# A change to a kernel

A Trainium2 kernel in Tile. Each change is traced through the code before it is run; then its result is given, and at the end why.

## The inputs

From the reference program:

~~~python
D_MODEL = 1024
BATCH = 1
SEQ = 1024
DEPTH = 1
D_MIX = D_MODEL
D_CONV = D_MIX // 2
CONV_GROUPS = 8
D_GLA = D_MIX - D_CONV
GLA_HEADS = 4
HEAD_V = D_GLA // GLA_HEADS
HEAD_K = HEAD_V // 2
D_GLA_K = GLA_HEADS * HEAD_K
GATE_RANK = 16
GATE_NORMALIZER = 16.0
CHUNK = 64
D_FF = 2816
CONV_WIDTH = 3
EPS = 1e-6
SPLIT_SIZES = (D_CONV, D_CONV, D_CONV,
               D_GLA_K, D_GLA_K, D_GLA, D_GLA,
               GATE_RANK, GATE_RANK)
D_IN = sum(SPLIT_SIZES)
kernel_name = "hybrid_shortconv_gla_convffn_encoder"
_drawn_inputs = setup_inputs
def setup_inputs(seed: int = 0) -> dict:
    key = jax.random.key(seed)
    ks = jax.random.split(key, 20)
    f32 = jnp.float32
    nrm = lambda k, shape, scale: jax.random.normal(k, shape, f32) * scale
    gain = lambda k, shape: 1.0 + 0.05 * jax.random.normal(k, shape, f32)
    return {
        "x": jax.random.normal(ks[0], (BATCH, SEQ, D_MODEL), f32),
        "norm_mix_pre": gain(ks[1], (DEPTH, D_MODEL)),
        "norm_mix_post": gain(ks[2], (DEPTH, D_MODEL)),
        "norm_ffn_pre": gain(ks[3], (DEPTH, D_MODEL)),
        "norm_ffn_post": gain(ks[4], (DEPTH, D_MODEL)),
        "w_in": nrm(ks[5], (DEPTH, D_MODEL, D_IN), D_MODEL ** -0.5),
        "conv_a": nrm(ks[6], (DEPTH, CONV_WIDTH, D_CONV), CONV_WIDTH ** -0.5),
        "gate_up_fwd": nrm(ks[7], (DEPTH, GATE_RANK, D_GLA_K), GATE_RANK ** -0.5),
        "gate_bias_fwd": nrm(ks[8], (DEPTH, D_GLA_K), 0.1),
        "gate_up_bwd": nrm(ks[9], (DEPTH, GATE_RANK, D_GLA_K), GATE_RANK ** -0.5),
        "gate_bias_bwd": nrm(ks[10], (DEPTH, D_GLA_K), 0.1),
        "gla_head_norm": gain(ks[11], (DEPTH, HEAD_V)),
        "w_out": nrm(ks[12], (DEPTH, D_MIX, D_MODEL), D_MIX ** -0.5),
        "w_up": nrm(ks[13], (DEPTH, D_MODEL, 2 * D_FF), D_MODEL ** -0.5),
        "conv_ffn": nrm(ks[14], (DEPTH, CONV_WIDTH, 2 * D_FF), CONV_WIDTH ** -0.5),
        "w_down": nrm(ks[15], (DEPTH, D_FF, D_MODEL), D_FF ** -0.5),
    }
def setup_inputs(seed=0):
    import zlib
    import numpy as np
    out = dict(_drawn_inputs(seed))
    spreads = {}
    factors = {'gate_bias_fwd': 4.621, 'gate_bias_bwd': 4.306}
    for name, (base, spread) in spreads.items():
        noise = np.random.default_rng([zlib.crc32(name.encode()), seed]).standard_normal(out[name].shape)
        drawn = base * np.exp(spread * noise) if base else spread * noise
        out[name] = jnp.asarray(drawn.astype(out[name].dtype))
    for name, factor in factors.items():
        out[name] = (out[name] * factor).astype(out[name].dtype)
    return out
~~~

## The kernel

This version passes the check below.

~~~python
from contextlib import ExitStack
import concourse.bass as bass
import concourse.tile as tile
from concourse import mybir
from concourse.masks import make_identity
from concourse._compat import with_exitstack
F32 = mybir.dt.float32
F32R = mybir.dt.float32r
I32 = mybir.dt.int32
AF = mybir.ActivationFunctionType
ALU = mybir.AluOpType
PSUM = bass.MemoryType.PSUM
DRAM = bass.MemoryType.DRAM
P = 128
D = 1024
L = 1024
KT = D // P
NT = L // P
HALF = 512
HEADS = 4
DK = 64
DV = 128
CH = 64
NC = L // CH
RANK = 16
FF = 2816
NFC = FF // P
EPS = 1e-6
O_GB, O_GC, O_GV, O_Q, O_K, O_V, O_GO, O_LR = 0, 512, 1024, 1536, 1792, 2048, 2560, 3072
VR = 544
VH = VR // 2
NQ = NFC // 2
@with_exitstack
def kernel_body(
    ctx: ExitStack,
    tc: tile.TileContext,
    x: bass.AP,
    norm_mix_pre: bass.AP,
    norm_mix_post: bass.AP,
    norm_ffn_pre: bass.AP,
    norm_ffn_post: bass.AP,
    w_in: bass.AP,
    conv_a: bass.AP,
    gate_up_fwd: bass.AP,
    gate_bias_fwd: bass.AP,
    gate_up_bwd: bass.AP,
    gate_bias_bwd: bass.AP,
    gla_head_norm: bass.AP,
    w_out: bass.AP,
    w_up: bass.AP,
    conv_ffn: bass.AP,
    w_down: bass.AP,
    out: bass.AP,
):
    nc = tc.nc
    x = x[0]
    out = out[0]
    w_in = w_in[0].rearrange("(k p) n -> p k n", p=P)
    w_out = w_out[0]
    w_up = w_up[0].rearrange("(k p) n -> p k n", p=P)
    w_down = w_down[0]
    cpool = ctx.enter_context(tc.tile_pool(name="cpool", bufs=1))
    actp = ctx.enter_context(tc.tile_pool(name="actp", bufs=4))
    ypool = ctx.enter_context(tc.tile_pool(name="ypool", bufs=8))
    wpool = ctx.enter_context(tc.tile_pool(name="wpool", bufs=6))
    rawp = ctx.enter_context(tc.tile_pool(name="rawp", bufs=3))
    psp = ctx.enter_context(tc.tile_pool(name="psp", bufs=4, space=PSUM))
    dramp = ctx.enter_context(tc.tile_pool(name="dramp", bufs=8, space=DRAM))
    def ps_tile(name):
        return psp.tile([P, 1024], F32, tag="ps", name=name)
    def act_tile(name):
        return actp.tile([P, KT, HALF], F32R, tag="act", name=name)
    ident = cpool.tile([P, P], F32, tag="ident", name="ident")
    make_identity(nc, ident)
    eps = cpool.tile([P, 1], F32, tag="eps", name="eps")
    nc.vector.memset(eps, EPS)
    small = ctx.enter_context(tc.tile_pool(name="small", bufs=4))
    pinned = [False]
    def keep(ins):
        return tc.keep_in_program_order(ins) if pinned[0] else ins
    def rstd_of(ss, width, rest=None):
        n = ss.shape[1]
        v = small.tile([P, n], F32, tag=f"rv{n}", name="rv")
        a = small.tile([P, n], F32, tag=f"rs{n}", name="rs")
        t = small.tile([P, n], F32, tag=f"rt{n}", name="rt")
        bias = eps[:, 0:1] if rest is None else rest
        keep(nc.scalar.activation(a, ss, AF.Ln, bias=bias, scale=1.0 / width))
        keep(nc.vector.tensor_scalar(v, ss, 1.0 / width, bias, op0=ALU.mult, op1=ALU.add))
        keep(nc.scalar.activation(a, a, AF.Exp, scale=-0.5))
        if n == 1:
            keep(nc.vector.scalar_tensor_tensor(t, a, v[:, 0:1], a, op0=ALU.mult, op1=ALU.mult))
        else:
            nc.vector.tensor_mul(t, a, a)
            nc.vector.tensor_mul(t, t, v)
        keep(nc.vector.tensor_scalar(t, t, -0.5, 1.5, op0=ALU.mult, op1=ALU.add))
        keep(nc.vector.tensor_mul(a, a, t))
        return a
    def gain_tile(pool, g, name, bufs):
        t = pool.tile([P, D], F32, tag=name, name=name, bufs=bufs)
        nc.sync.dma_start(out=t, in_=g[0:1, :].broadcast_to([P, D]))
        return t
    def split_weight(raw, shape, name, pool=None, tag="w"):
        pool = pool or wpool
        hi = pool.tile(shape, F32R, tag=tag, name=name + "h")
        lo = pool.tile(shape, F32R, tag=tag, name=name + "l")
        nc.scalar.copy(hi, raw)
        nc.vector.tensor_sub(lo, raw, hi.bitcast(F32))
        return hi, lo
    def load_cols(pieces, name):
        n = sum(w for _, _, w in pieces)
        raw = rawp.tile([P, KT, n], F32, tag="raw", name=name + "r")
        o = 0
        for src, c0, w in pieces:
            nc.sync.dma_start(out=raw[:, :, o : o + w], in_=src[:, :, c0 : c0 + w])
            o += w
        return split_weight(raw, [P, KT, n], name)
    def act_table(name):
        tc.keep_in_program_order(nc.scalar.preload_act_table_set(name))
    def feature_chunk_halves(w, act, name, apart=False):
        wh, wl = w
        ps = ps_tile(name)
        for hf in range(2):
            if apart and hf:
                ps = ps_tile(name + "b")
            o = ps[:, hf * HALF : (hf + 1) * HALF]
            xh, xl = act[hf]
            for k in range(KT):
                keep(nc.tensor.matmul(o, wh[:, k, :], xh[:, k, :], start=(k == 0), stop=False))
                keep(nc.tensor.matmul(o, wh[:, k, :], xl[:, k, :], start=False, stop=False))
                keep(nc.tensor.matmul(o, wl[:, k, :], xh[:, k, :], start=False, stop=(k == KT - 1)))
                if k == KT // 2 - 1:
                    yield
            yield ps
    between = []
    def feature_chunk(w, act, name):
        wh, wl = w
        ps = ps_tile(name)
        o = [ps[:, hf * HALF : (hf + 1) * HALF] for hf in range(2)]
        for k in range(KT):
            for a, wt in ((0, wh), (1, wh), (0, wl)):
                for hf in range(2):
                    nc.tensor.matmul(o[hf], wt[:, k, :], act[hf][a][:, k, :], start=(k == 0 and wt is wh and a == 0),
                                     stop=(k == KT - 1 and wt is wl))
            if between:
                between.pop(0)()
        return ps
    def transpose_steps(h, act, t, name, parts=1):
        hi, lo = act[t // 4]
        sl = slice((t % 4) * P, (t % 4 + 1) * P)
        pieces = []
        for i in range(parts):
            ks = slice(i * KT // parts, (i + 1) * KT // parts)
            ps = ps_tile(f"{name}_{i}")[:, 0 : D // parts].rearrange("p (k t) -> p k t", t=P)
            for k in range(ks.start, ks.stop):
                keep(nc.tensor.transpose(ps[:, k - ks.start, :], h[:, k * P : (k + 1) * P], ident))
            pieces.append((ks, ps))
        yield
        for ks, ps in pieces:
            keep(nc.scalar.copy(hi[:, ks, sl], ps))
        yield
        for ks, ps in pieces:
            keep(nc.vector.tensor_sub(lo[:, ks, sl], ps, hi[:, ks, sl].bitcast(F32)))
    def transpose_split(h, act, t, name, parts=1):
        for _ in transpose_steps(h, act, t, name, parts):
            pass
    hT = [(act_tile(f"hTh{i}"), act_tile(f"hTl{i}")) for i in range(2)]
    mix = ExitStack()
    gp = mix.enter_context(tc.tile_pool(name="gp", bufs=1))
    V = [gp.tile([P, HEADS * DV], F32, tag=f"V{t}", name=f"V{t}") for t in range(NT)]
    lrT = gp.tile([96, L], F32R, tag="lrT", name="lrT")
    NPB = 21
    prm = cpool.tile([P, P + NPB], F32, tag="prm", name="prm")
    act_table("natural_log_exp_and_others")
    with ExitStack() as n1:
        np_ = n1.enter_context(tc.tile_pool(name="np", bufs=2))
        xts = [np_.tile([P, D], F32, tag="x", name=f"x{t}", bufs=4) for t in range(NT)]
        lr96 = np_.tile([P, NT, 96], F32R, tag="lr96", name="lr96", bufs=1)
        def load_x(t):
            nc.sync.dma_start(out=xts[t], in_=x[t * P : (t + 1) * P, :])
        def load_vr(i):
            pool = rawp if i < 3 else np_
            raw = pool.tile([P, 2, VR], F32, tag="raw", name=f"vr{i}r", bufs=3 if i < 3 else 1)
            nc.sync.dma_start(out=raw[:, :, 0:512], in_=w_in[:, 2 * i : 2 * i + 2, O_V : O_V + 512])
            nc.sync.dma_start(out=raw[:, :, 512:VR], in_=w_in[:, 2 * i : 2 * i + 2, O_LR : O_LR + 32])
            return raw
        load_x(0)
        g1 = gain_tile(np_, norm_mix_pre, "g1", 1)
        vraw = [load_vr(0), load_vr(1)]
        load_x(1)
        vraw += [load_vr(2), load_vr(3)]
        load_x(2)
        load_x(3)
        hs = [None] * NT
        def vr_tiles(i):
            pool = wpool if i < 3 else np_
            return [pool.tile([P, 2, VR], F32R, tag="w", name=f"vr{i}{c}") for c in "hl"]
        vrw = [vr_tiles(i) for i in range(4)]
        def split_hi(i):
            keep(nc.scalar.copy(vrw[i][0], vraw[i]))
        def split_lo(i):
            keep(nc.vector.tensor_sub(vrw[i][1], vraw[i], vrw[i][0].bitcast(F32)))
        def norm_stats(t):
            hs[t] = h = np_.tile([P, D], F32, tag="h", name=f"h{t}")
            ss = small.tile([P, 1], F32, tag="ss", name=f"ss{t}")
            keep(nc.scalar.activation(h, xts[t], AF.Square, accum_out=ss))
            return rstd_of(ss, D)
        def norm_scale(t, rs, parts=1):
            for i in range(parts):
                r = slice(i * D // parts, (i + 1) * D // parts)
                keep(nc.vector.scalar_tensor_tensor(hs[t][:, r], xts[t][:, r], rs[:, 0:1], g1[:, r],
                                                    op0=ALU.mult, op1=ALU.mult))
        def proj_v(t, order):
            ps = ps_tile(f"pv{t}")
            th, tl = hT[t // 4]
            sl = slice((t % 4) * P, (t % 4 + 1) * P)
            for j, (k, i) in enumerate(order):
                wh, wl = vrw[k // 2]
                a, w = ((th, wh), (tl, wh), (th, wl))[i]
                for n in range(2):
                    keep(nc.tensor.matmul(ps[:, n * 512 : n * 512 + VH], a[:, k, sl],
                                          w[:, k % 2, n * VH : (n + 1) * VH],
                                          start=(j == 0), stop=(j == 3 * KT - 1)))
                yield
            nc.scalar.copy(V[t][:, 0:VH], ps[:, 0:VH])
            nc.scalar.copy(V[t][:, VH:512], ps[:, 512 : 512 + 512 - VH])
            lr = ps[:, 512 + 512 - VH : 512 + VH]
            z = lr96[:, t, :]
            nc.vector.tensor_copy(z[:, 0:32], lr)
            nc.vector.tensor_sub(z[:, 32:64], lr, z[:, 0:32].bitcast(F32))
            nc.vector.tensor_copy(z[:, 64:96], z[:, 0:32].bitcast(F32))
        def take(it, n):
            for _ in range(n):
                next(it, None)
        pinned[0] = True
        rs = norm_stats(0)
        norm_scale(0, rs, 2)
        split_hi(0)
        split_lo(0)
        transpose_split(hs[0], hT, 0, "tx0", 2)
        split_hi(1)
        split_lo(1)
        norm_scale(1, norm_stats(1))
        split_hi(2)
        order = [(0, 0), (1, 0), (0, 2), (1, 2), (2, 0), (3, 0), (0, 1), (1, 1), (2, 1), (3, 1), (2, 2), (3, 2)]
        order += [(k, i) for ks in ((4, 5), (6, 7)) for i in (0, 1) for k in ks] + [(k, 2) for k in range(4, KT)]
        pv = proj_v(0, order)
        take(pv, 16)
        ht = transpose_steps(hs[1], hT, 1, "tx1")
        take(ht, 1)
        split_hi(3)
        split_lo(2)
        take(ht, 1)
        split_lo(3)
        take(ht, 1)
        norm_scale(2, norm_stats(2))
        take(pv, 9)
        order = [(k, i) for i in (0, 2, 1) for k in range(KT)]
        for t in range(1, NT):
            pv = proj_v(t, order)
            if t == 1:
                take(pv, 12)
            if t + 2 < NT:
                norm_scale(t + 2, norm_stats(t + 2))
            if t + 1 < NT:
                transpose_split(hs[t + 1], hT, t + 1, f"tx{t + 1}")
            if t + 3 < NT:
                load_x(t + 3)
            take(pv, 25)
            if t == 2:
                pinned[0] = False
        stk = np_.tile([P, 2, P], F32, tag="stk", name="stk", bufs=1)
        cf = conv_ffn[0].rearrange("t (r p) -> (t r) p", p=P)
        nc.sync.dma_start(out=stk[:, 0, :], in_=cf[0:P, :])
        nc.sync.dma_start(out=stk[0:4, 1, :], in_=cf[P : P + 4, :])
        nc.sync.dma_start(out=stk[4:16, 1, :], in_=conv_a[0].rearrange("t (r p) -> (t r) p", p=P))
        nc.sync.dma_start(out=stk[16:17, 1, :], in_=gla_head_norm[0:1, :])
        nc.sync.dma_start(out=stk[17:21, 1, 0:DK], in_=gate_bias_fwd[0].rearrange("(h p) -> h p", p=DK))
        nc.sync.dma_start(out=stk[17:21, 1, DK:P], in_=gate_bias_bwd[0].rearrange("(h p) -> h p", p=DK))
        pp = ps_tile("pprm")
        nc.tensor.transpose(pp[:, 0:P], stk[:, 0, :], ident)
        nc.tensor.transpose(pp[:, P : P + NPB], stk[0:NPB, 1, :], ident[0:NPB, 0:NPB])
        nc.vector.tensor_copy(prm, pp[:, 0 : P + NPB])
        pt = ps_tile("plr")
        for t in range(NT):
            nc.tensor.transpose(pt[0:96, t * P : (t + 1) * P], lr96[:, t, :].bitcast(F32), ident)
        nc.vector.tensor_copy(lrT, pt[0:96, :])
    def ffn_tap(t, r):
        return prm[:, t * 44 + r : t * 44 + r + 1]
    def conv_tap(t, r):
        return prm[:, 132 + t * 4 + r : 132 + t * 4 + r + 1]
    g_head = prm[:, 144:145]
    def gate_bias(h):
        return prm[:, 145 + h : 146 + h]
    up_raw = gp.tile([32, HEADS, P], F32, tag="upraw", name="upraw")
    up96 = gp.tile([96, HEADS, P], F32R, tag="up96", name="up96")
    nc.gpsimd.memset(up_raw, 0.0)
    nc.sync.dma_start(out=up_raw[0:RANK, :, 0:DK], in_=gate_up_fwd[0].rearrange("r (h d) -> r h d", d=DK))
    nc.sync.dma_start(out=up_raw[RANK : 2 * RANK, :, DK:P], in_=gate_up_bwd[0].rearrange("r (h d) -> r h d", d=DK))
    nc.vector.tensor_copy(up96[0:32], up_raw)
    nc.vector.tensor_copy(up96[32:64], up_raw)
    nc.vector.tensor_sub(up96[64:96], up_raw, up96[0:32].bitcast(F32))
    mask = gp.tile([P, 2, CH], I32, tag="mask", name="mask")
    rst = gp.tile([P, NC, CH], F32, tag="rst", name="rst")
    rstv = rst.rearrange("p c i -> p (c i)")
    Am = gp.tile([P, 2, HALF], F32, tag="Am", name="Am")
    mtmp = Am.rearrange("p a i -> p (a i)")[:, 0 : 2 * CH].rearrange("p (a i) -> p a i", a=2)
    nc.gpsimd.memset(mtmp, 1.0)
    for hf in range(2):
        r = slice(hf * CH, (hf + 1) * CH)
        nc.gpsimd.affine_select(out=mtmp[r, 0, :], in_=mtmp[r, 0, :], pattern=[[1, CH]], base=0,
                                channel_multiplier=-1, compare_op=ALU.is_ge, fill=0.0)
        nc.gpsimd.affine_select(out=mtmp[r, 1, :], in_=mtmp[r, 1, :], pattern=[[-1, CH]], base=0,
                                channel_multiplier=1, compare_op=ALU.is_ge, fill=0.0)
    nc.vector.tensor_copy(mask, mtmp)
    nc.gpsimd.memset(rst, 1.0)
    nc.gpsimd.memset(rst[0:DK, :, 0:1], 0.0)
    nc.gpsimd.memset(rst[DK:P, :, CH - 1 : CH], 0.0)
    nc.gpsimd.memset(Am, 0.0)
    mp = mix.enter_context(tc.tile_pool(name="mp", bufs=1))
    def unit(tag, name, dt=F32, bufs=1):
        return mp.tile([P, L], dt, tag=tag, name=name, bufs=bufs)
    yT = [None] * KT
    def gla_head(h):
        w = load_cols([(w_in, O_Q + h * DK, DK), (w_in, O_K + h * DK, DK)], f"qk{h}")
        ps = feature_chunk(w, hT, f"pqk{h}")
        qd = unit("qd", f"qd{h}", bufs=2)
        kd = unit("kd", f"kd{h}")
        nc.scalar.activation(qd[0:DK], ps[0:DK], AF.Copy, scale=DK ** -0.5)
        nc.scalar.activation(qd[DK:P], ps[0:DK], AF.Copy, scale=DK ** -0.5)
        nc.vector.tensor_copy(kd[0:DK], ps[DK:P])
        nc.scalar.copy(kd[DK:P], ps[DK:P])
        yield
        pg = ps_tile(f"pg{h}")
        for hf in range(2):
            nc.tensor.matmul(pg[:, hf * HALF : (hf + 1) * HALF], up96[:, h, :], lrT[:, hf * HALF : (hf + 1) * HALF],
                             start=True, stop=True)
        m = unit("m", f"m{h}")
        cum = unit("cum", f"cum{h}")
        nc.scalar.activation(cum, pg, AF.Abs, bias=gate_bias(h))
        nc.vector.tensor_scalar(m, pg, gate_bias(h), 0.0, op0=ALU.add, op1=ALU.min)
        nc.scalar.activation(cum, cum, AF.Exp, scale=-1.0)
        nc.scalar.activation(cum, cum, AF.Ln, bias=1.0)
        nc.vector.tensor_sub(m, m, cum)
        nc.vector.tensor_tensor_scan(cum[0:DK], rstv[0:DK], m[0:DK], 0.0, op0=ALU.mult, op1=ALU.add)
        nc.vector.tensor_tensor_scan(cum[DK:P, ::-1], rstv[DK:P, ::-1], m[DK:P, ::-1], 0.0, op0=ALU.mult, op1=ALU.add)
        cl = small.tile([P, NC], F32, tag="cl", name=f"cl{h}")
        dec = small.tile([P, NC], F32, tag="dec", name=f"dec{h}")
        cumv = cum.rearrange("p (c i) -> p c i", i=CH)
        nc.vector.tensor_copy(cl[0:DK], cumv[0:DK, :, CH - 1])
        nc.vector.tensor_copy(cl[DK:P], cumv[DK:P, :, 0])
        s = 1.0 / 16.0
        nc.scalar.activation(dec, cl, AF.Exp, scale=s)
        kin = unit("kin", f"kin{h}")
        nc.scalar.activation(m, cum, AF.Exp, scale=s)
        nc.scalar.activation(kin, cum, AF.Exp, scale=-s)
        nc.vector.tensor_sub(cumv, cl.unsqueeze(2).to_broadcast([P, NC, CH]), cumv)
        nc.scalar.activation(cum, cum, AF.Exp, scale=s)
        nc.vector.tensor_mul(qd, qd, m)
        nc.vector.tensor_mul(kin, kin, kd)
        nc.vector.tensor_mul(cum, cum, kd)
        yield
        pk = ps_tile(f"pko{h}")
        for t in range(NT):
            nc.tensor.transpose(pk[:, t * P : (t + 1) * P], cum[:, t * P : (t + 1) * P], ident)
        koT = unit("koT", f"koT{h}")
        nc.scalar.copy(koT, pk)
        A = mp.tile([P, HALF], F32, tag="A", name=f"A{h}")
        S = mp.tile([P, NC, DV], F32, tag="S", name=f"S{h}")
        nc.gpsimd.memset(S[0:DK, 0, :], 0.0)
        nc.gpsimd.memset(S[DK:P, NC - 1, :], 0.0)
        tiles = {}
        def scores(i):
            if i == 0:
                tiles["sc"] = ps_tile(f"sc{h}")
            sc = tiles["sc"]
            for c in range(4 * i, 4 * i + 4):
                r = slice((c % 2) * CH, (c % 2 + 1) * CH)
                tk = slice(c * CH, (c + 1) * CH)
                for d in range(2):
                    dr = slice(d * DK, (d + 1) * DK)
                    o0 = d * HALF + (c // 2) * CH
                    nc.tensor.matmul(sc[r, o0 : o0 + CH], kin[dr, tk], qd[dr, tk], start=True, stop=True)
            if i == 3:
                for d in range(2):
                    nc.vector.copy_predicated(
                        Am[:, d, :].rearrange("p (c i) -> p c i", i=CH),
                        mask[:, d : d + 1, :].to_broadcast([P, NC // 2, CH]),
                        sc[:, d * HALF : (d + 1) * HALF].rearrange("p (c i) -> p c i", i=CH))
                nc.vector.tensor_add(A, Am[:, 0, :], Am[:, 1, :])
        def states(i):
            b = i // 2
            if i % 2 == 0:
                tiles["kv"] = ps_tile(f"kv{h}_{b}")
            kv = tiles["kv"]
            for c8 in range(4 * (i % 2), 4 * (i % 2) + 4):
                t = b * 4 + c8 // 2
                par = c8 % 2
                r = slice(par * CH, (par + 1) * CH)
                o0 = par * HALF + (c8 // 2) * DV
                nc.tensor.matmul(kv[:, o0 : o0 + DV], koT[r, t * P : (t + 1) * P], V[t][r, h * DV : (h + 1) * DV],
                                 start=True, stop=True)
            if i % 2 == 0:
                return
            kvv = kv.rearrange("p (a i d) -> p a i d", a=2, d=DV)
            for par in range(2):
                lo_c = b * 8 + par
                n = 4 if lo_c + 6 + 1 <= NC - 1 else 3
                nc.scalar.copy(S[0:DK, lo_c + 1 : lo_c + 1 + 2 * n - 1 : 2, :], kvv[0:DK, par, 0:n, :])
                i0 = 1 if lo_c == 0 else 0
                c0 = lo_c + 2 * i0
                n = 4 - i0
                nc.scalar.copy(S[DK:P, c0 - 1 : c0 - 1 + 2 * n - 1 : 2, :], kvv[DK:P, par, i0:4, :])
            if b == 1:
                scan()
        def step_f(c):
            nc.vector.scalar_tensor_tensor(S[0:DK, c + 1, :], S[0:DK, c, :], dec[0:DK, c : c + 1], S[0:DK, c + 1, :],
                                           op0=ALU.mult, op1=ALU.add)
        def step_b(c):
            nc.vector.scalar_tensor_tensor(S[DK:P, c - 1, :], S[DK:P, c, :], dec[DK:P, c : c + 1], S[DK:P, c - 1, :],
                                           op0=ALU.mult, op1=ALU.add)
        def scan():
            for c in range(1, 8):
                step_f(c)
            for i in range(8, 15):
                step_b(NC + 6 - i)
                step_f(i)
            for c in range(7, 0, -1):
                step_b(c)
        for step, i in ((scores, 0), (states, 0), (states, 1), (states, 2), (states, 3), (scores, 1), (scores, 2), (scores, 3)):
            between.append(lambda step=step, i=i: step(i))
        yield
        po = ps_tile(f"po{h}")
        for c in range(NC):
            par = c % 2
            r = slice(par * CH, (par + 1) * CH)
            t = c // 2
            o = po[r, t * DV : (t + 1) * DV]
            nc.tensor.matmul(o, qd[:, c * CH : (c + 1) * CH], S[:, c, :], start=True, stop=False)
            nc.tensor.matmul(o, A[r, t * CH : (t + 1) * CH], V[t][r, h * DV : (h + 1) * DV], start=False, stop=True)
        on = unit("sq", f"on{h}")
        ov = on.rearrange("p (t d) -> p t d", d=DV)
        nc.scalar.activation(on, po, AF.Square)
        ss = small.tile([P, NT], F32, tag="ssh", name=f"ssh{h}")
        nc.vector.reduce_sum(out=ss, in_=ov, axis=mybir.AxisListType.X)
        rs = rstd_of(ss, DV)
        nc.vector.tensor_mul(ov, po.rearrange("p (t d) -> p t d", d=DV), rs.unsqueeze(2).to_broadcast([P, NT, DV]))
        yield
        pt = ps_tile(f"pot{h}")
        for t in range(NT):
            nc.tensor.transpose(pt[:, t * P : (t + 1) * P], on[:, t * P : (t + 1) * P], ident)
        nc.vector.scalar_tensor_tensor(yT[4 + h], pt, g_head, yT[4 + h], op0=ALU.mult, op1=ALU.mult)
    def swish_gate(h):
        w = load_cols([(w_in, O_GO + h * P, P)], f"go{h}")
        ps = feature_chunk(w, hT, f"pgo{h}")
        yT[4 + h] = ypool.tile([P, L], F32, tag="y", name=f"yT{4 + h}")
        nc.scalar.activation(yT[4 + h], ps, AF.Silu)
    def conv_tile(j, last):
        w = load_cols([(w_in, O_GC + j * P, P)], f"gc{j}")
        ps = feature_chunk(w, hT, f"pgc{j}")
        c = unit("cc", f"c{j}")
        nc.scalar.copy(c, ps)
        yield
        w = load_cols([(w_in, O_GV + j * P, P)], f"gv{j}")
        ps = feature_chunk(w, hT, f"pgv{j}")
        nc.vector.tensor_mul(c, c, ps)
        u = unit("cu", f"u{j}")
        nc.scalar.activation(u, c, AF.Copy, scale=conv_tap(1, j))
        nc.vector.scalar_tensor_tensor(u[:, 1:L], c[:, 0 : L - 1], conv_tap(0, j), u[:, 1:L], op0=ALU.mult, op1=ALU.add)
        nc.vector.scalar_tensor_tensor(u[:, 0 : L - 1], c[:, 1:L], conv_tap(2, j), u[:, 0 : L - 1],
                                       op0=ALU.mult, op1=ALU.add)
        yield
        w = load_cols([(w_in, O_GB + j * P, P)], f"gb{j}")
        yT[j] = ypool.tile([P, L], F32, tag="y", name=f"yT{j}")
        if last:
            pinned[0] = True
            for i, ps in enumerate(feature_chunk_halves(w, hT, f"pgb{j}", True)):
                if i % 2:
                    r = slice(i // 2 * HALF, (i // 2 + 1) * HALF)
                    nc.vector.tensor_mul(yT[j][:, r], u[:, r], ps[:, r])
            pinned[0] = False
        else:
            nc.vector.tensor_mul(yT[j], u, feature_chunk(w, hT, f"pgb{j}"))
    def conv_steps():
        for j in range(4):
            yield from conv_tile(j, j == 3)
            yield
    fill = conv_steps()
    gla = [gla_head(h) for h in range(HEADS)]
    for h in range(HEADS):
        swish_gate(h)
    act_table("natural_log_exp_and_others")
    next(gla[0])
    next(gla[0])
    next(fill)
    next(gla[1])
    for h in range(HEADS):
        next(gla[h])
        next(fill)
        if h + 1 < HEADS:
            next(gla[h + 1])
        next(fill)
        next(gla[h])
        if h + 2 < HEADS:
            next(gla[h + 2])
        else:
            next(fill, None)
        next(gla[h], None)
    for _ in fill:
        pass
    mix.close()
    ffn = ctx.enter_context(ExitStack())
    act2 = ffn.enter_context(tc.tile_pool(name="act2", bufs=3))
    w2p = ffn.enter_context(tc.tile_pool(name="w2p", bufs=4))
    def act2_tile(name, shape=(P, KT, HALF)):
        return act2.tile(list(shape), F32R, tag="act2", name=name)
    def split(hi, lo, src):
        nc.scalar.copy(hi, src)
        nc.vector.tensor_sub(lo, src, hi.bitcast(F32))
    korder = [4, 5, 6, 7, 0, 1, 2, 3]
    wo_h = [act2_tile(f"woh{g}", (P, 4, D)) for g in range(2)]
    wo_l = act2_tile("wol0", (P, 4, D))
    wo = {}
    for i, k in enumerate(korder):
        raw = rawp.tile([P, D], F32, tag="raw", name=f"wo{k}r")
        nc.sync.dma_start(out=raw, in_=w_out[k * P : (k + 1) * P, :])
        lo = wo_l[:, i, :] if i < 4 else w2p.tile([P, D], F32R, tag="w", name=f"wol{k}")
        wo[k] = (wo_h[i // 4][:, i % 4, :], lo)
        split(*wo[k], raw)
    yS = [(act_tile(f"yh{i}"), act_tile(f"yl{i}")) for i in range(2)]
    def split_y(hf):
        for k in korder:
            split(yS[hf][0][:, k, :], yS[hf][1][:, k, :], yT[k][:, hf * HALF : (hf + 1) * HALF])
    x2d = [dramp.tile([P, D], F32, tag="x2d", name=f"x2d{t}") for t in range(NT)]
    ep = ExitStack()
    op = ep.enter_context(tc.tile_pool(name="op", bufs=2))
    gpost = gain_tile(op, norm_mix_post, "gpost", 1)
    g2 = gain_tile(op, norm_ffn_pre, "g2", 1)
    hn = [None] * NT
    def row_tile(name):
        return ypool.tile([P, D], F32, tag="y", name=name)
    def w_out_tile(t):
        xt = op.tile([P, D], F32, tag="xr", name=f"xr{t}")
        nc.sync.dma_start(out=xt, in_=x[t * P : (t + 1) * P, :])
        ps = ps_tile(f"pw{t}")
        yh, yl = yS[t // 4]
        sl = slice((t % 4) * P, (t % 4 + 1) * P)
        for i, k in enumerate(korder):
            wh, wl = wo[k]
            for q, (a, w) in enumerate(((yh, wh), (yh, wl), (yl, wh))):
                for n in range(2):
                    ins = nc.tensor.matmul(ps[:, n * HALF : (n + 1) * HALF], a[:, k, sl], w[:, n * HALF : (n + 1) * HALF],
                                           start=(i == 0 and q == 0), stop=(i == KT - 1 and q == 2))
                    if t == 0:
                        tc.keep_in_program_order(ins)
        tmp = row_tile(f"tmp{t}")
        hn[t] = tmp
        ss = small.tile([P, 1], F32, tag="ss", name=f"ssy{t}")
        nc.scalar.activation(tmp, ps, AF.Square, accum_out=ss)
        rs = rstd_of(ss, D)
        x2 = row_tile(f"x2_{t}")
        nc.vector.scalar_tensor_tensor(x2, ps, rs[:, 0:1], gpost, op0=ALU.mult, op1=ALU.mult)
        nc.vector.tensor_add(x2, x2, xt)
        nc.sync.dma_start(out=x2d[t], in_=x2)
        ss = small.tile([P, 1], F32, tag="ss", name=f"ssx{t}")
        nc.scalar.activation(tmp, x2, AF.Square, accum_out=ss)
        rs = rstd_of(ss, D)
        nc.vector.scalar_tensor_tensor(tmp, x2, rs[:, 0:1], g2, op0=ALU.mult, op1=ALU.mult)
    b1 = []
    sums = [None] * 4
    b22 = [None] * 2
    def h2_transpose(t):
        ps = ps_tile(f"tx2_{t}").rearrange("p (k t) -> p k t", t=P)
        for k in range(KT):
            nc.tensor.transpose(ps[:, k, :], hn[t][:, k * P : (k + 1) * P], ident)
        i = t % 4
        sl = slice(i * P, (i + 1) * P)
        if t == 0:
            b1.extend((act_tile("b1h"), act_tile("b1l")))
        if t < 4:
            split(b1[0][:, :, sl], b1[1][:, :, sl], ps)
            return
        if i % 2 == 0:
            b22[i // 2] = row_tile(f"b22_{i}").rearrange("p (i k t) -> p i k t", i=2, t=P)
        last = b22[i // 2][:, i % 2]
        sums[i] = row_tile(f"sums{i}").rearrange("p (k t) -> p k t", t=P)
        t3, t2 = sums[i][:, 0:4], sums[i][:, 4:8]
        nc.scalar.copy(last, ps[:, 4:8, :])
        nc.vector.tensor_sub(t3, last, ps[:, 0:4, :])
        nc.vector.tensor_add(t2, t3, b1[0][:, 0:4, sl].bitcast(F32))
        nc.vector.tensor_add(t2, t2, b1[1][:, 0:4, sl].bitcast(F32))
    split_y(0)
    w_out_tile(0)
    split_y(1)
    for t in range(1, 5):
        w_out_tile(t)
    h2_transpose(0)
    h2_transpose(1)
    w_out_tile(5)
    h2_transpose(2)
    h2_transpose(3)
    n_w = [0]
    def w_tile(name, shape):
        n_w[0] += 1
        pool = wpool if n_w[0] % 10 < 6 else w2p
        return pool.tile(shape, F32R, tag="w", name=name)
    def product(o, a, b, start):
        (ah, al), (bh, bl) = a, b
        for k in range(4):
            for q, (w, m) in enumerate(((ah, bh), (ah, bl), (al, bh))):
                nc.tensor.matmul(o, w[:, k, :], m[:, k, :], start=start and k == 0 and q == 0, stop=k == 3 and q == 2,
                                 skip_group_check=True)
    def load_chunk(r):
        raw = rawp.tile([P, KT, P], F32, tag="raw", name=f"u{r}r")
        nc.sync.dma_start(out=raw, in_=w_up[:, :, r * P : (r + 1) * P])
        return raw
    def split_gate(c, rg):
        h, l = (w_tile(f"ug{c}{x}", [P, KT, P]) for x in "hl")
        split(h, l, rg)
        return (h[:, 0:4], l[:, 0:4]), (h[:, 4:8], l[:, 4:8])
    def split_sums(c, z, name):
        h, l = (w_tile(f"us{c}{name}{x}", [P, 2, 4, P]) for x in "hl")
        split(h, l, z)
        return (h[:, 0], l[:, 0]), (h[:, 1], l[:, 1])
    def split_last(c, rv):
        w = w_tile(f"uv{c}", [P, 2, 4, P])
        split(w[:, 0], w[:, 1], rv[:, 4:8, :])
        return w[:, 0], w[:, 1]
    def weight_sums(c, rg, rv):
        s12, s34 = (sp.tile([P, 2, 4, P], F32, tag="s", name=f"us{c}{x}") for x in ("12", "34"))
        nc.gpsimd.tensor_add(s12[:, 0], rv[:, 0:4, :], rv[:, 4:8, :])
        nc.gpsimd.tensor_sub(s34[:, 0], rg[:, 0:4, :], rv[:, 0:4, :])
        nc.gpsimd.tensor_sub(s12[:, 1], s12[:, 0], rg[:, 0:4, :])
        nc.gpsimd.tensor_sub(s34[:, 1], rg[:, 4:8, :], s12[:, 1])
        return s12, s34
    pair = {}
    N_EARLY = 3
    def begin_loads(c):
        pair.setdefault(c, {}).update(rg=load_chunk(c), rv=load_chunk(NFC + c))
    def begin(c, gate_alone=False):
        if gate_alone:
            pair[c] = dict(rg=load_chunk(c))
        else:
            begin_loads(c)
        pair[c]["a11"], pair[c]["a12"] = split_gate(c, pair[c]["rg"])
    def first(c, cv=None):
        s = pair[c]
        s["ab"] = ab = ps_tile(f"pab{c}")
        s["cv"] = row_tile(f"cv{c}") if cv is None else cv
        product(ab[:, 0:HALF], s["a11"], (b1[0][:, 0:4], b1[1][:, 0:4]), True)
        nc.scalar.copy(s["cv"][:, 0:HALF], ab[:, 0:HALF])
    def second(c):
        s = pair[c]
        product(s["ab"][:, 0:HALF], s["a12"], (b1[0][:, 4:8], b1[1][:, 4:8]), False)
    begin(0)
    w_out_tile(6)
    h2_transpose(4)
    begin(1, True)
    begin(2, True)
    w_out_tile(7)
    ep.close()
    sp = ffn.enter_context(tc.tile_pool(name="sp", bufs=3))
    def early_cv(c):
        return sp.tile([P, D], F32, tag="z", bufs=2, name=f"cv{c}")
    h2_transpose(5)
    first(0)
    h2_transpose(6)
    first(1, early_cv(1))
    h2_transpose(7)
    second(0)
    first(2, early_cv(2))
    second(1)
    second(2)
    T = {}
    def block_tile(n, name):
        T[n] = act_tile(name) if n in (1, 2) else act2_tile(name)
        v = T[n].rearrange("p (a k) t -> p a k t", a=2)
        T[n] = (v[:, 0], v[:, 1])
        return T[n]
    def split_block(n, src):
        h, l = block_tile(n, f"t{n}")
        for i in range(4):
            sl = slice(i * P, (i + 1) * P)
            split(h[:, :, sl], l[:, :, sl], src(i))
    def last_block(i):
        return b22[i // 2][:, i % 2]
    def sum_1(i):
        t1, t2 = sums[i][:, 0:4], sums[i][:, 4:8]
        nc.vector.tensor_sub(t1, last_block(i), t2)
        return t1
    def sum_4(i):
        sl = slice(i * P, (i + 1) * P)
        t4 = sums[i][:, 4:8]
        nc.gpsimd.tensor_sub(t4, b1[0][:, 4:8, sl].bitcast(F32), t4)
        nc.gpsimd.tensor_add(t4, t4, b1[1][:, 4:8, sl].bitcast(F32))
        return t4
    def sum_weights(c):
        s = pair[c]
        s["s12"], s["s34"] = weight_sums(c, s["rg"], s["rv"])
    sum_weights(0)
    split_block(2, lambda i: sums[i][:, 4:8])
    pair[0]["s1"], pair[0]["s2"] = split_sums(0, pair[0]["s12"], "a")
    split_block(3, lambda i: sums[i][:, 0:4])
    pair[0]["s3"], pair[0]["s4"] = split_sums(0, pair[0]["s34"], "b")
    split_block(1, sum_1)
    split_block(4, sum_4)
    pair[0]["a22"] = split_last(0, pair[0]["rv"])
    split_block(5, last_block)
    act_d = [dramp.tile([P, 7, HALF], F32, tag="actd", name=f"actd{q}", bufs=NQ) for q in range(NQ)]
    wd_d = [dramp.tile([P, 4, HALF], F32, tag="wdd", name=f"wdd{q}", bufs=NQ) for q in range(NQ)]
    odd = {}
    cpair = [None]
    def dwconv(r, src, name):
        u = row_tile(name)
        nc.scalar.activation(u, src, AF.Copy, scale=ffn_tap(1, r))
        nc.vector.scalar_tensor_tensor(u[:, 1:L], src[:, 0 : L - 1], ffn_tap(0, r), u[:, 1:L], op0=ALU.mult, op1=ALU.add)
        nc.vector.scalar_tensor_tensor(u[:, 0 : L - 1], src[:, 1:L], ffn_tap(2, r), u[:, 0 : L - 1],
                                       op0=ALU.mult, op1=ALU.add)
        return u
    def sixth(c):
        s = pair[c]
        product(s["ab"][:, HALF:L], s["s2"], T[2], True)
        s["cg"] = row_tile(f"cg{c}")
        nc.vector.tensor_add(s["cg"][:, HALF:L], s["cv"][:, 0:HALF], s["ab"][:, HALF:L])
    def up(c, before=iter(())):
        s = pair[c]
        n = c + 1
        t = pair.setdefault(n, {}) if n < NFC else None
        if t is not None:
            begin_loads(n)
            sum_weights(n)
        if c >= N_EARLY and (c % 2 == 1 or c == NFC - 2):
            down_sums(c // 2 - 1 if c % 2 else NQ - 1)
        if c % 2 == 0:
            cpair[0] = ps_tile(f"pc{c}")
        pc = cpair[0][:, (c % 2) * HALF : (c % 2 + 1) * HALF]
        lo, hi = slice(0, HALF), slice(HALF, L)
        early = c < N_EARLY
        if not early:
            first(c)
        ab, cv = s["ab"], s["cv"]
        pa, pb = ab[:, 0:HALF], ab[:, HALF:L]
        if not early or c == 0:
            sixth(c)
        cg = s["cg"]
        if t is not None and "a11" not in t:
            t["a11"], t["a12"] = split_gate(n, t["rg"])
        next(before, None)
        if not early:
            second(c)
        if n < N_EARLY:
            t["s1"], t["s2"] = split_sums(n, t["s12"], "a")
            sixth(n)
        nc.scalar.copy(cg[:, lo], pa)
        product(pb, s["s3"], T[3], False)
        nc.vector.tensor_add(cv[:, hi], cv[:, lo], pb)
        if t is not None and n >= N_EARLY:
            t["s1"], t["s2"] = split_sums(n, t["s12"], "a")
        next(before, None)
        product(pc, s["s1"], T[1], True)
        nc.vector.tensor_add(cv[:, hi], cv[:, hi], pc)
        product(pb, s["a22"], T[4], False)
        nc.vector.tensor_add(cv[:, lo], cv[:, lo], pb)
        if t is not None:
            t["s3"], t["s4"] = split_sums(n, t["s34"], "b")
        next(before, None)
        product(pc, s["s4"], T[5], False)
        nc.vector.tensor_add(cg[:, hi], cg[:, hi], pc)
        if t is not None:
            t["a22"] = split_last(n, t["rv"])
        for _ in before:
            pass
        del pair[c]
        return gate_and_store(c, cg, cv)
    def gate_and_store(c, cg, cv):
        lo, hi = slice(0, HALF), slice(HALF, L)
        uv = dwconv(NFC + c, cv, f"uv{c}")
        yield
        ug = dwconv(c, cg, f"uu{c}")
        nc.scalar.activation(ug, ug, AF.Silu)
        yield
        nc.vector.tensor_mul(ug, ug, uv)
        q = c // 2
        if c % 2 == 0:
            odd[q] = ug
            nc.sync.dma_start(out=act_d[q][:, 0, :], in_=ug[:, lo])
            return
        a1, a2 = odd[q], ug
        nc.sync.dma_start(out=act_d[q][:, 1:3, :].rearrange("p a t -> p (a t)"), in_=a2)
        z12, z34 = (row_tile(f"as{q}{x}").rearrange("p (a t) -> p a t", a=2) for x in ("12", "34"))
        nc.vector.tensor_add(z12[:, 0], a1[:, hi], a2[:, hi])
        nc.vector.tensor_sub(z34[:, 0], a1[:, lo], a1[:, hi])
        yield
        nc.vector.tensor_sub(z12[:, 1], z12[:, 0], a1[:, lo])
        nc.vector.tensor_sub(z34[:, 1], a2[:, lo], z12[:, 1])
        nc.sync.dma_start(out=act_d[q][:, 3:5, :], in_=z12)
        nc.sync.dma_start(out=act_d[q][:, 5:7, :], in_=z34)
    def down_sums(q):
        w1, w2 = (rawp.tile([P, D], F32, tag="raw", name=f"wd{2 * q + i}r") for i in range(2))
        for i, w in enumerate((w1, w2)):
            nc.sync.dma_start(out=w, in_=w_down[(2 * q + i) * P : (2 * q + i + 1) * P, :])
        lo, hi = slice(0, HALF), slice(HALF, D)
        z12, z34 = (sp.tile([P, 2, HALF], F32, tag="z", bufs=2, name=f"ws{q}{x}") for x in ("12", "34"))
        nc.gpsimd.tensor_sub(z12[:, 0], w1[:, hi], w1[:, lo])
        nc.gpsimd.tensor_sub(z34[:, 0], w2[:, hi], w1[:, hi])
        nc.gpsimd.tensor_sub(z12[:, 1], w2[:, hi], z12[:, 0])
        nc.gpsimd.tensor_sub(z34[:, 1], w2[:, lo], z12[:, 1])
        nc.sync.dma_start(out=wd_d[q][:, 0:2, :], in_=z12)
        nc.sync.dma_start(out=wd_d[q][:, 2:4, :], in_=z34)
    rest = iter(())
    for c in range(NFC):
        rest = up(c, rest)
    for _ in rest:
        pass
    act_table("natural_log_exp_and_others")
    gpost2 = sp.tile([P, D], F32, tag="s", name="gpost2")
    nc.sync.dma_start(out=gpost2, in_=norm_ffn_post[0:1, :].broadcast_to([P, D]))
    which = {1: (0, None, 0, 0), 2: (1, None, 1, 0), 3: (6, None, 1, HALF), 4: (2, 3), 5: (3, 0), 6: (4, 1), 7: (5, 2)}
    n_op, n_raw = [0], [0]
    def operands(m, q, tile=None):
        n_raw[0] += 1
        if n_raw[0] % 5 < 3:
            raw = rawp.tile([P, 2, HALF], F32, tag="raw", name=f"d{m}_{q}r")
        else:
            raw = sp.tile([P, 2, HALF], F32, tag="z", bufs=2, name=f"d{m}_{q}r")
        w = which[m]
        nc.sync.dma_start(out=raw[:, 0, :], in_=act_d[q][:, w[0], :])
        if w[1] is None:
            r = (2 * q + w[2]) * P
            nc.sync.dma_start(out=raw[:, 1, :], in_=w_down[r : r + P, w[3] : w[3] + HALF])
        else:
            nc.sync.dma_start(out=raw[:, 1, :], in_=wd_d[q][:, w[1], :])
        if m == 1 and q < 4:
            h, l = (w_tile(f"d{m}_{q}{x}", [P, 2, HALF]) for x in "hl")
        else:
            if q % 2 == 0:
                n_op[0] += 1
                open_tile[0] = act2_tile(f"d{m}_{q}") if n_op[0] % 7 in (1, 3, 5) else act_tile(f"d{m}_{q}")
            b = open_tile[0][:, 4 * (q % 2) : 4 * (q % 2) + 4, :]
            h, l = b[:, 0:2], b[:, 2:4]
        split(h, l, raw)
        return h, l
    open_tile = [None]
    def passes(o, h, l, t, start, stop, r=slice(0, HALF)):
        sl = slice(t * P, (t + 1) * P)
        for i, (a, b) in enumerate(((h, h), (h, l), (l, h))):
            nc.tensor.matmul(o, a[:, 0, sl], b[:, 1, r], start=start and i == 0, stop=stop and i == 2,
                             skip_group_check=True)
    def big_product(m, banks, start):
        for q in range(NQ):
            h, l = operands(m, q)
            for t in range(4):
                passes(banks[t], h, l, t, start and q == 0, q == NQ - 1)
    def four_banks(name):
        tiles = [ps_tile(f"{name}{i}") for i in range(2)]
        return [tiles[t // 2][:, (t % 2) * HALF : (t % 2 + 1) * HALF] for t in range(4)]
    lo, hi = slice(0, HALF), slice(HALF, D)
    y = [row_tile(f"y{t}") for t in range(NT)]
    pa = four_banks("pda")
    big_product(1, pa, True)
    for t in range(4):
        nc.scalar.copy(y[4 + t][:, lo], pa[t])
    pb = four_banks("pdb")
    big_product(6, pb, True)
    for t in range(4):
        nc.vector.tensor_add(y[t][:, hi], y[4 + t][:, lo], pb[t])
    big_product(2, pa, False)
    for t in range(4):
        nc.scalar.copy(y[t][:, lo], pa[t])
    big_product(7, pb, False)
    for t in range(4):
        nc.vector.tensor_add(y[4 + t][:, hi], y[4 + t][:, lo], pb[t])
    pa = four_banks("pdc")
    big_product(5, pa, True)
    for t in range(4):
        nc.vector.tensor_add(y[4 + t][:, hi], y[4 + t][:, hi], pa[t])
    big_product(4, pb, False)
    for t in range(4):
        nc.vector.tensor_add(y[4 + t][:, lo], y[4 + t][:, lo], pb[t])
    ops3 = [operands(3, q) for q in range(NQ)]
    def out_tile(t):
        x2 = sp.tile([P, D], F32, tag="s", name=f"x2r{t}")
        nc.sync.dma_start(out=x2, in_=x2d[t])
        o = w_tile(f"o{t}", [P, D]).bitcast(F32)
        yg = w_tile(f"yg{t}", [P, D]).bitcast(F32)
        ss = small.tile([P, 3], F32, tag="ssf", name=f"ssf{t}")
        return x2, o, yg, ss
    def finish(t, x2, yg, o, rs):
        for r in (lo, hi) if t == 3 else (slice(0, D),):
            nc.vector.scalar_tensor_tensor(o[:, r], yg[:, r], rs[:, 0:1], x2[:, r], op0=ALU.mult, op1=ALU.add)
            nc.sync.dma_start(out=out[t * P : (t + 1) * P, r], in_=o[:, r])
    for t in range(4, NT):
        x2, o, yg, ss = out_tile(t)
        nc.scalar.activation(o, y[t], AF.Square, accum_out=ss[:, 0:1])
        nc.gpsimd.tensor_mul(yg, y[t], gpost2)
        finish(t, x2, yg, o, rstd_of(ss[:, 0:1], D))
    for t in range(4):
        x2, o, yg, ss = out_tile(t)
        nc.scalar.activation(o[:, lo], y[t][:, lo], AF.Square, accum_out=ss[:, 0:1])
        nc.gpsimd.tensor_mul(yg[:, lo], y[t][:, lo], gpost2[:, lo])
        rest = eps[:, 0:1]
        edges = (0, 256, HALF) if t == 3 else (0, HALF)
        n_p = len(edges) - 1
        for i, (e0, e1) in enumerate(zip(edges, edges[1:])):
            r = slice(HALF + e0, HALF + e1)
            bank, fresh = pa[t], t == 3 and i == 1
            if fresh:
                nc.vector.tensor_add(y[t][:, r], y[t][:, r], bank[:, e0:e1])
                bank = ps_tile("pdl")
            for q in range(NQ):
                passes(bank[:, e0:e1], *ops3[q], t, fresh and q == 0, q == NQ - 1, slice(e0, e1))
            nc.vector.tensor_add(y[t][:, r], y[t][:, r], bank[:, e0:e1])
            nc.scalar.activation(o[:, r], y[t][:, r], AF.Square, accum_out=ss[:, i + 1 : i + 2])
            mul = nc.vector.tensor_mul if t == 3 and i == n_p - 1 else nc.gpsimd.tensor_mul
            s1 = ss[:, i : i + 1]
            nc.vector.tensor_scalar(s1, s1, 1.0 / D, rest, op0=ALU.mult, op1=ALU.add)
            rest = s1
            mul(yg[:, r], y[t][:, r], gpost2[:, r])
        finish(t, x2, yg, o, rstd_of(ss[:, n_p : n_p + 1], D, rest))
    ffn.close()
_INS = ['x', 'norm_mix_pre', 'norm_mix_post', 'norm_ffn_pre', 'norm_ffn_post', 'w_in', 'conv_a',
        'gate_up_fwd', 'gate_bias_fwd', 'gate_up_bwd', 'gate_bias_bwd', 'gla_head_norm',
        'w_out', 'w_up', 'conv_ffn', 'w_down']
_OUTS = [((1, 1024, 1024), 'float32')]
def kernel(**inputs):
    import numpy as _np
    import concourse.bacc as _bacc
    import concourse.tile as _tile
    from concourse import mybir as _mybir
    from concourse.bass_utils import run_bass_kernel_spmd as _run
    nc = _bacc.Bacc("TRN2", target_bir_lowering=False, num_devices=1, dynamic_dma_scratch_size=1024)
    arrays, args = {}, []
    for name in _INS:
        a = _np.ascontiguousarray(inputs[name])
        arrays[f"in_{name}_dram"] = a
        args.append(nc.dram_tensor(f"in_{name}_dram", a.shape, _mybir.dt.from_np(a.dtype), kind="ExternalInput").ap())
    for i, (shape, dtype) in enumerate(_OUTS):
        dt = _mybir.dt.from_np(_np.dtype(dtype))
        args.append(nc.dram_tensor(f"out_{i}_dram", shape, dt, kind="ExternalOutput").ap())
    with _tile.TileContext(nc) as tc:
        kernel_body(tc, *args)
    r = _run(nc, [arrays], core_ids=[0])
    got = tuple(r.results[0][f"out_{i}_dram"] for i in range(len(_OUTS)))
    return got[0]
~~~

## The check

Each version is built for the chip and then run in the instruction-level simulator with its race detector on. The run must end, and the outputs must be finite and agree with the reference within bounds. A version can fail by a data race, a semaphore race, a deadlock, NaN or inf, wrong values, a read of memory that it has not written, or a refusal by the build. The simulator fills memory that was never written with NaN and refuses most reads of bytes that still belong to an earlier tile. Tile gives a tile its slot at its first write; tiles of one tag take their slots in the order in which the code first writes them, while other ready work may be reordered; a deadlock over slots is found when the kernel is built.

## Change 1, to the kernel above

~~~diff
--- before.py
+++ after.py
@@ -609,8 +609,14 @@
             for q, (w, m) in enumerate(((ah, bh), (ah, bl), (al, bh))):
                 nc.tensor.matmul(o, w[:, k, :], m[:, k, :], start=start and k == 0 and q == 0, stop=k == 3 and q == 2,
                                  skip_group_check=True)
-    def load_chunk(r):
-        raw = rawp.tile([P, KT, P], F32, tag="raw", name=f"u{r}r")
+    n_raw = [0]
+    def raw_tile(shape, name, spread=True):
+        n_raw[0] += spread
+        if spread and n_raw[0] % 5 >= 3:
+            return sp.tile(shape, F32, tag="r", bufs=2, name=name)
+        return rawp.tile(shape, F32, tag="raw", name=name)
+    def load_chunk(r, spread=True):
+        raw = raw_tile([P, KT, P], f"u{r}r", spread)
         nc.sync.dma_start(out=raw, in_=w_up[:, :, r * P : (r + 1) * P])
         return raw
     def split_gate(c, rg):
@@ -634,13 +640,13 @@
         return s12, s34
     pair = {}
     N_EARLY = 3
-    def begin_loads(c):
-        pair.setdefault(c, {}).update(rg=load_chunk(c), rv=load_chunk(NFC + c))
+    def begin_loads(c, spread=True):
+        pair.setdefault(c, {}).update(rg=load_chunk(c, spread), rv=load_chunk(NFC + c, spread))
     def begin(c, gate_alone=False):
         if gate_alone:
-            pair[c] = dict(rg=load_chunk(c))
+            pair[c] = dict(rg=load_chunk(c, False))
         else:
-            begin_loads(c)
+            begin_loads(c, False)
         pair[c]["a11"], pair[c]["a12"] = split_gate(c, pair[c]["rg"])
     def first(c, cv=None):
         s = pair[c]
@@ -660,7 +666,7 @@
     ep.close()
     sp = ffn.enter_context(tc.tile_pool(name="sp", bufs=3))
     def early_cv(c):
-        return sp.tile([P, D], F32, tag="z", bufs=2, name=f"cv{c}")
+        return sp.tile([P, D], F32, tag="r", bufs=2, name=f"cv{c}")
     h2_transpose(5)
     first(0)
     h2_transpose(6)
@@ -726,7 +732,7 @@
         n = c + 1
         t = pair.setdefault(n, {}) if n < NFC else None
         if t is not None:
-            begin_loads(n)
+            begin_loads(n, n > N_EARLY)
             sum_weights(n)
         if c >= N_EARLY and (c % 2 == 1 or c == NFC - 2):
             down_sums(c // 2 - 1 if c % 2 else NQ - 1)
@@ -795,17 +801,16 @@
         nc.sync.dma_start(out=act_d[q][:, 3:5, :], in_=z12)
         nc.sync.dma_start(out=act_d[q][:, 5:7, :], in_=z34)
     def down_sums(q):
-        w1, w2 = (rawp.tile([P, D], F32, tag="raw", name=f"wd{2 * q + i}r") for i in range(2))
+        w1, w2 = (raw_tile([P, D], f"wd{2 * q + i}r") for i in range(2))
         for i, w in enumerate((w1, w2)):
             nc.sync.dma_start(out=w, in_=w_down[(2 * q + i) * P : (2 * q + i + 1) * P, :])
         lo, hi = slice(0, HALF), slice(HALF, D)
-        z12, z34 = (sp.tile([P, 2, HALF], F32, tag="z", bufs=2, name=f"ws{q}{x}") for x in ("12", "34"))
-        nc.gpsimd.tensor_sub(z12[:, 0], w1[:, hi], w1[:, lo])
-        nc.gpsimd.tensor_sub(z34[:, 0], w2[:, hi], w1[:, hi])
-        nc.gpsimd.tensor_sub(z12[:, 1], w2[:, hi], z12[:, 0])
-        nc.gpsimd.tensor_sub(z34[:, 1], w2[:, lo], z12[:, 1])
-        nc.sync.dma_start(out=wd_d[q][:, 0:2, :], in_=z12)
-        nc.sync.dma_start(out=wd_d[q][:, 2:4, :], in_=z34)
+        nc.gpsimd.tensor_sub(w1[:, lo], w1[:, hi], w1[:, lo])
+        nc.gpsimd.tensor_sub(w1[:, hi], w2[:, hi], w1[:, hi])
+        nc.gpsimd.tensor_sub(w2[:, hi], w2[:, hi], w1[:, lo])
+        nc.gpsimd.tensor_sub(w2[:, lo], w2[:, lo], w2[:, hi])
+        for i, w in enumerate((w1, w2)):
+            nc.sync.dma_start(out=wd_d[q][:, 2 * i : 2 * i + 2, :].rearrange("p a t -> p (a t)"), in_=w)
     rest = iter(())
     for c in range(NFC):
         rest = up(c, rest)
@@ -814,14 +819,10 @@
     act_table("natural_log_exp_and_others")
     gpost2 = sp.tile([P, D], F32, tag="s", name="gpost2")
     nc.sync.dma_start(out=gpost2, in_=norm_ffn_post[0:1, :].broadcast_to([P, D]))
-    which = {1: (0, None, 0, 0), 2: (1, None, 1, 0), 3: (6, None, 1, HALF), 4: (2, 3), 5: (3, 0), 6: (4, 1), 7: (5, 2)}
-    n_op, n_raw = [0], [0]
+    which = {1: (0, None, 0, 0), 2: (1, None, 1, 0), 3: (6, None, 1, HALF), 4: (2, 2), 5: (3, 0), 6: (4, 3), 7: (5, 1)}
+    n_op = [0]
     def operands(m, q, tile=None):
-        n_raw[0] += 1
-        if n_raw[0] % 5 < 3:
-            raw = rawp.tile([P, 2, HALF], F32, tag="raw", name=f"d{m}_{q}r")
-        else:
-            raw = sp.tile([P, 2, HALF], F32, tag="z", bufs=2, name=f"d{m}_{q}r")
+        raw = raw_tile([P, 2, HALF], f"d{m}_{q}r")
         w = which[m]
         nc.sync.dma_start(out=raw[:, 0, :], in_=act_d[q][:, w[0], :])
         if w[1] is None:
~~~

### Trace

1. The hunks, in order.
- `raw_tile`: new counter `n_raw`; counts with `% 5 >= 3` go to `sp` tag "r" (2 slots), the rest to `rawp` tag "raw" (3 slots). `load_chunk` gains `spread`.
- `begin_loads`/`begin`: the early loads pass `spread=False`.
- `early_cv`: tag "z" becomes tag "r".
- `up`: `begin_loads(n, n > N_EARLY)`.
- `down_sums`: `w1`, `w2` come from `raw_tile`; four GpSimd subtractions in place; `z12`/`z34` removed; new layout of `wd_d[q]`.
- `which`: second index of products 4, 6, 7 changed; second `n_raw` removed; `operands` uses `raw_tile`.

2. Names. Is `sp` bound when `raw_tile` first uses it? `begin(0)`, `begin(1, True)` and `begin(2, True)` run before `sp = ...`, all with `spread=False`, so `if spread and ...` short-circuits. `n_raw[0] += spread` adds 0. The first spread call is `begin_loads(4, True)` in `up(3)`, long after the binding. `n_raw` now has one definition.

3. Space. Tag "z" has no remaining user: `early_cv`, `down_sums` and `operands` were its three. It held 2 slots of 4096 B per partition. Tag "r" tiles: `[P, D]`, `[P, KT, P]`, `[P, 2, HALF]`, each 1024 fp32 = 4096 B, 2 slots. All three sites pass `bufs=2`. Net growth 0 B. "raw" stays sized by `[P, 2, VR]` = 4352 B.

4. Values in `down_sums`. Write B11 = w1 lo, B12 = w1 hi, B21 = w2 lo, B22 = w2 hi.
Old contents: index 0 = T1 = B12−B11; index 1 = T2 = B22−T1; index 2 = T3 = B22−B12; index 3 = T4 = B21−T2.
New lines in order:
- `tensor_sub(w1[:, lo], w1[:, hi], w1[:, lo])`: w1 lo = B12−B11 = T1.
- `tensor_sub(w1[:, hi], w2[:, hi], w1[:, hi])`: w1 hi = B22−B12 = T3. B12 was last needed by the line before; B22 is still the loaded value.
- `tensor_sub(w2[:, hi], w2[:, hi], w1[:, lo])`: w2 hi = B22−T1 = T2.
- `tensor_sub(w2[:, lo], w2[:, lo], w2[:, hi])`: w2 lo = B21−T2 = T4.
No original value is read after being overwritten.

5. Layout against `which`. The stores put w1 at indices 0:2 and w2 at 2:4: index 0 = T1, 1 = T3, 2 = T4, 3 = T2. All four indices are written before any `operands` call.
- m=4: old index 3 (T4), new 2 = T4.
- m=5: old 0 (T1), new 0 = T1.
- m=6: old 1 (T2), new 3 = T2.
- m=7: old 2 (T3), new 1 = T3.
All four match. The slice `2*i : 2*i+2` of `[P, 4, HALF]` is 1024 contiguous elements per row, so the `(a t)` merge matches `[P, D]`.

6. Legality and order of the subtractions. All operands are fp32 SBUF, all 128 partitions; no PSUM on GpSimd. Where output and input overlap, they are the same slice element for element. The Trainium skill ("GPSIMD Engine Reference") warns that consecutive Pool instructions do not order the cores, a hazard when one core reads partitions another wrote. Here each partition reads only itself. Line 2 overwrites what line 1 reads, lines 3 and 4 read earlier results; these are accesses of the same tiles, and Tile tracks them. The stores read `w1`/`w2` after those writes, and the slot's release depends on the store. The waits removed with `z12`/`z34` guarded only those tiles.

7. Tag "r", early part. Order of first writes: cv1 (`first(1)`), cv2 (`first(2)`), then the first spread tile. Counts: `up(3)` loads rg4 = 1, rv4 = 2 (raw), then `down_sums(0)` w1 = 3, w2 = 4 (both "r"). When are cv1 and cv2 free? The last reader of cv1 is `dwconv` in `gate_and_store(1)`, run by the first `next(before, None)` in `up(2)`. For cv2 it is the first `next(before, None)` in `up(3)`, which stands after `down_sums(0)` in the code. Is that a cycle? The old code had the same shape with `z34`, but the test is on dependencies: that `dwconv` needs cv2, finished in `up(2)`, and a "y" slot. Neither hangs on w2 of `down_sums(0)`, whose only readers are the GpSimd lines and the store. The GpSimd work for pair 4 (`sum_weights(4)`) precedes them in code. The next "r" tile is count 8.

8. Why `n > N_EARLY`? For n = 1, 2, 3 the loads stay in "raw", as before the change, so nothing asks for "r" while both cv tiles are being built. The "raw" sequence through `up(2)` is unchanged.

9. Steady trips. A cycle needs a tile whose slot holder is released only after that tile is written.
- `up(4)`: rg5 = 5, rv5 = 6 (raw). rv5 takes the slot pressure of rv3, rg4, rv4: rg4 is released by `split_gate(4)`, rv3 by `split_last(3)`, both earlier.
- `up(5)`: rg6 = 7 (raw), rv6 = 8 ("r"), w1 = 9 ("r"), w2 = 10 (raw). Count 8 and 9 wait for tiles 3 and 4, released by their stores. w2 needs one of rg5, rv5, rg6; rg5 ended in `up(4)`.
- `up(7)`: 13, 14 are rg8, rv8, both "r". 13 waits on rv6 (`split_last(6)` in `up(5)`), 14 on the store of count 9. w1, w2 = 15, 16 in raw follow rg7, rv7 = 11, 12, both finished in `up(6)`.
- `up(9)`: rg10 = 19 ("r"), beside rv9 = 18; rv10, w1, w2 = 20, 21, 22 fill raw exactly, after 15, 16, 17, all finished earlier.
- `up(11)`: rg12, rv12, w1 = 25, 26, 27 fill raw; w2 = 28 in "r".
- Last trips: `up(19)` takes 49 to 52, `up(20)` takes rg21 = 53, rv21 = 54 ("r") and w = 55, 56; `up(21)` has no loads and takes w = 57 (raw), 58 ("r"). Count 58 waits on rg21, released by `split_gate(21)` in `up(20)`.
Any run of four consecutive counts holds at most three raw and two "r" tiles, so one trip's tiles never wait on each other. The old code put all four in three raw slots; the demand is now lighter.

10. Holding time. `w1`/`w2` now live until their DRAM store. The store depends only on the two loads and four subtractions, and comes in code before any later load into that slot. That delays a slot without closing a loop.

11. `operands`. 7 × 11 = 77 calls, counts 59 to 135. Each raw tile is written in both halves by two DMAs, read once by `split(h, l, raw)`, then free. `ops3` keeps `h`, `l`, not `raw`. The tiles still rotate over five slots, three raw then two "r", with only the phase shifted.

12. Weighing. Values, layout, names and space all close. The riskiest new access is the in-place rewrite of `w1`/`w2` read back through `wd_d`; the new `which` line closes it, index by index. The residual risk is a slot deadlock on tag "r" at `down_sums(0)`, where w2 waits for cv2, and step 7 found no cycle. The version is expected to pass.

Verdict before the run: it passes the check (chance of passing: 88 in 100).

### Result

The version passed the check. It also gave the right result on a Trainium2 chip.

## Why change 1 passed

A near version deadlocked:

~~~text
DeadlockException: Deadlock detected!
Tile u2r_3892 (needed by I-3893, InstDMACopy from kernel.py::620) is waiting for a slot of tag 'r' of pool 'sp' (bufs=2); all of that tag's slots are held by cv1_3613, cv2_3654.
Tile wd1r_4100 (needed by I-4102, InstDMACopy from kernel.py::806) is waiting for a slot of tag 'raw' of pool 'rawp' (bufs=3); all of that tag's slots are held by u25r_3993, u3r_3991, u4r_4089.
If the tiles on a line above must be live at the same time, raise bufs= for their tag or give some of them another tag.
  line 940, in kernel: with _tile.TileContext(nc) as tc:
~~~

From that version to this one:

~~~diff
--- before.py
+++ after.py
@@ -733,5 +733,5 @@
         t = pair.setdefault(n, {}) if n < NFC else None
         if t is not None:
-            begin_loads(n)
+            begin_loads(n, n > N_EARLY)
             sum_weights(n)
         if c >= N_EARLY and (c % 2 == 1 or c == NFC - 2):
~~~

The weak place is tag "r" of `sp` (`bufs=2`). `early_cv` fills both slots with cv1 and cv2 before the `up` loop, and `raw_tile` now draws on the same tag. The rule, from the code and the message: a tile must not wait for a slot of its tag when the holders of all of that tag's slots need that tile in order to finish.

`begin_loads(n, n > N_EARLY)` keeps the loads for n = 1, 2, 3 in "raw" and uncounted. The first "r" requests are counts 3 and 4, in `down_sums(0)` in `up(3)`. By then the `dwconv` of cv1 already stands in `up(2)`, and cv2 lacks only its own `dwconv`, which needs neither tile.

The near version has `begin_loads(n)`, so counting starts in `up(0)` (1, 2), and `up(1)` sends u2r and its partner (3, 4) to "r". This is the message's first line. cv2 is freed only after products built by `weight_sums` from both loads. cv1 is stuck too, as the message lists it among the holders: its `dwconv` tile of tag "y" is written after the `cg` tile of `sixth(2)`, which needs u2r.

The second line fits the same count: u3r, u25r, u4r are 5, 6, 7, and wd1r is 10. It is likely a consequence of the first, since those holders wait on the stalled pair. That deadlock was found at build, so no program reached a chip.

The trace in hindsight. Step 8 decided it, naming `n > N_EARLY` as the guard, though it did not follow the cycle that the guard prevents. Step 7's counts (3 and 4 as first "r" tiles) hold; its "y" slot was asserted, not counted, and the build settles that doubt.

Step 9 is false in "rv5 takes the slot pressure of rv3, rg4, rv4": those three precede rg5; rv5 follows rg4, rv4, rg5. The closing still holds, since rg4 is freed in `up(3)`.

Step 4 is false in "B12 was last needed by the line before": the second subtraction itself reads `w1[:, hi]`, element for element in place.

Step 3 is false in "All three sites pass `bufs=2`": tag "r" is named at two sites, `raw_tile` and `early_cv`; both pass `bufs=2`, so the space count holds.

Counts 1 to 58 and 59 to 135 recount correctly. The chip result supports the in-place layout and `which`.

To carry over, when a change routes rotating load tiles into a tag that also holds long-lived tiles, run the counter by hand to the first requests on that tag and check that at each of them some current holder can be released without the requesting tile.
